# A change to a kernel

A Trainium2 kernel in Tile. Each change is traced through the code before it is run; then its result is given, and at the end why.

## The inputs

From the reference program:

~~~python
D_MODEL = 1024
BATCH = 1
SEQ = 4096
DEPTH = 1
CHUNK = 64
D_MIX = D_MODEL
SB_WIDTH = D_MIX // 2
SB_HEADS = 8
SB_HEAD_DIM = SB_WIDTH // SB_HEADS
SB_BLOCK = 128
HG_WIDTH = D_MIX - SB_WIDTH
HG_EXPAND = 128
HG_HEADS = HG_WIDTH // HG_EXPAND
PLE_DIM = 256
N_GROUPS = 4
EXPERTS_PER_GROUP = 8
N_EXPERTS = N_GROUPS * EXPERTS_PER_GROUP
TOP_K = 2
D_EXPERT = D_MODEL // 2
EPS = 1e-6
IN_COLS = 3 * SB_WIDTH + 4 * HG_WIDTH
kernel_name = "hymba_sb_hgrn2_hmoe_ple"
_drawn_inputs = setup_inputs
def setup_inputs(seed: int = 0) -> dict:
    key = jax.random.key(seed)
    ks = jax.random.split(key, 20)
    f32 = jnp.float32
    def nrm(k, shape, scale):
        return jax.random.normal(k, shape, f32) * scale
    def gain(k, shape):
        return 1.0 + 0.01 * jax.random.normal(k, shape, f32)
    return {
        "x": nrm(ks[0], (BATCH, SEQ, D_MODEL), 1.0),
        "p": nrm(ks[1], (DEPTH, BATCH, SEQ, PLE_DIM), 1.0),
        "attn_norm_w": gain(ks[2], (DEPTH, D_MODEL)),
        "w_in": nrm(ks[3], (DEPTH, D_MODEL, IN_COLS), D_MODEL ** -0.5),
        "sb_norm_w": gain(ks[4], (DEPTH, SB_WIDTH)),
        "hg_lower_bounds": nrm(ks[5], (DEPTH + 1, HG_WIDTH), 0.5),
        "hg_norm_w": gain(ks[6], (DEPTH, HG_WIDTH)),
        "w_out": nrm(ks[7], (DEPTH, D_MIX, D_MODEL), D_MIX ** -0.5),
        "ffn_norm_w": gain(ks[8], (DEPTH, D_MODEL)),
        "w_group_router": nrm(ks[9], (DEPTH, D_MODEL, N_GROUPS), D_MODEL ** -0.5),
        "b_group_router": nrm(ks[10], (DEPTH, N_GROUPS), 0.01),
        "w_expert_router": nrm(ks[11], (DEPTH, D_MODEL, N_EXPERTS), D_MODEL ** -0.5),
        "b_expert_router": nrm(ks[12], (DEPTH, N_EXPERTS), 0.01),
        "w_exp_gate": nrm(ks[13], (DEPTH, N_EXPERTS, D_MODEL, D_EXPERT), D_MODEL ** -0.5),
        "w_exp_up": nrm(ks[14], (DEPTH, N_EXPERTS, D_MODEL, D_EXPERT), D_MODEL ** -0.5),
        "w_exp_down": nrm(ks[15], (DEPTH, N_EXPERTS, D_EXPERT, D_MODEL), D_EXPERT ** -0.5),
        "ple_norm_w": gain(ks[16], (DEPTH, D_MODEL)),
        "w_ple_proj": nrm(ks[17], (DEPTH, PLE_DIM, D_MODEL), PLE_DIM ** -0.5),
        "w_ple_gate": nrm(ks[18], (DEPTH, D_MODEL, D_MODEL), D_MODEL ** -0.5),
        "final_norm_w": gain(ks[19], (D_MODEL,)),
    }
def setup_inputs(seed=0):
    import zlib
    import numpy as np
    out = dict(_drawn_inputs(seed))
    spreads = {}
    factors = {'attn_norm_w': 3.569,
     'sb_norm_w': 14.101,
     'hg_norm_w': 6.247,
     'ffn_norm_w': 3.826,
     'b_group_router': 5.013,
     'b_expert_router': 13.23,
     'ple_norm_w': 64.0,
     'final_norm_w': 32.209}
    for name, (base, spread) in spreads.items():
        noise = np.random.default_rng([zlib.crc32(name.encode()), seed]).standard_normal(out[name].shape)
        drawn = base * np.exp(spread * noise) if base else spread * noise
        out[name] = __import__('jax').numpy.asarray(drawn.astype(out[name].dtype))
    for name, factor in factors.items():
        out[name] = (out[name] * factor).astype(out[name].dtype)
    return out
~~~

## The kernel

This version passes the check below. Parts that the changes do not touch are left out, as marked.

~~~python
from contextlib import ExitStack
import concourse.bass as bass
import concourse.tile as tile
from concourse import mybir
from concourse.masks import make_identity
F32 = mybir.dt.float32
F32R = mybir.dt.float32r
BF = mybir.dt.bfloat16
I32 = mybir.dt.int32
U8 = mybir.dt.uint8
AF = mybir.ActivationFunctionType
OP = mybir.AluOpType
AX = mybir.AxisListType
PSUM = bass.MemoryType.PSUM
DRAM = bass.MemoryType.DRAM
EPS = 1e-6
T = 4096
D = 1024
P = 128
KC = D // P
def weave(main, *sides):
    ev = [((i + 0.5) / len(main), 0, i, f) for i, f in enumerate(main)]
    for j, side in enumerate(sides):
        if isinstance(side, list):
            ev += [(at, j + 1, i, f) for i, (at, f) in enumerate(side)]
            continue
        st, lo, hi = side
        ev += [(lo + (hi - lo) * (i + 0.5) / len(st), j + 1, i, f) for i, f in enumerate(st)]
    ev.sort(key=lambda e: e[:3])
    for e in ev:
        e[3]()
# ... lines 32 to 36 left out
    nc.vector.tensor_scalar(v, ms, scale, eps, op0=OP.mult, op1=OP.add)
# ... lines 38 to 40 left out
    for _ in range(3):
# ... lines 42 to 49 left out
def mm3(nc, out, ph, pl, rh, rl, first=True, last=True):
    nc.tensor.matmul(out, ph, rh, start=first, stop=False)
    nc.tensor.matmul(out, ph, rl, start=False, stop=False)
    nc.tensor.matmul(out, pl, rh, start=False, stop=last)
def consts(tc, nc, pool):
    C = {}
# ... lines 56 to 63 left out
    def __init__(self, nc, pool, raw):
        self.nc, self.pool, self.raw = nc, pool, raw
        self.g = {}
# ... lines 67 to 70 left out
                self.g[key] = [self.pool.tile([P, KC, 512], F32R, name="W", tag="W") for _ in range(2)]
# ... lines 72 to 84 left out
def mix_phase(tc, nc, x, anw, w_in, lbd, mix, qd, kd, vd, atd, C, flag, wp, atp, next_weights):
    with tc.tile_pool(name="gw", bufs=1) as gw, tc.tile_pool(name="r4", bufs=3) as r4p, \
# ... lines 87 to 92 left out
            return r4p.tile([P, 2, 512], F32, name="raw", tag="r4")
        W = Weights(nc, wp, raw)
        X, AT = {}, {}
# ... lines 96 to 114 left out
            def tr(g):
                ps = ptp.tile([P, 2, CH], F32, name="xtp", tag="tp")
                for j in range(2):
                    for b in range(BPC):
                        k = g * 2 + j
                        nc.tensor.transpose(ps[:, j, b * P:(b + 1) * P], X[c][b][:, k * P:(k + 1) * P], C["id"])
                f = tm.tile([P, 2, CH], F32, name="on", tag="on")
                nc.scalar.activation(f, ps, AF.Copy)
                h = AT[c][:, 0, 2 * g:2 * g + 2, :]
                nc.scalar.activation(h, f, AF.Copy)
                nc.vector.tensor_tensor(AT[c][:, 1, 2 * g:2 * g + 2, :], f, h.bitcast(F32), op=OP.subtract)
                nc.sync.dma_start(atd[c][:, g * 512:(g + 1) * 512], f.rearrange("p k t -> p (k t)"))
# ... lines 127 to 146 left out
        for _, f in prep(0):
            f()
        wv = w_in.rearrange("(k p) n -> p k n", p=P)
# ... lines 150 to 168 left out
        for B in LEV:
# ... lines 170 to 196 left out
        ps = {}
# ... lines 198 to 265 left out
                sp = tm.tile([P, 512], F32, name="sp", tag="sp")
# ... lines 267 to 278 left out
                    nc.tensor.transpose(pt[:, j, :], S[h][:, j * P:(j + 1) * P], C["id"])
# ... lines 280 to 294 left out
                    sq = tm.tile([P, 512], F32, name="on", tag="on")
# ... lines 296 to 303 left out
                on = tm.tile([P, NH, HD], F32, name="on", tag="on")
# ... lines 305 to 344 left out
                    sg = tm.tile([P, 512], F32, name="sp", tag="sp")[:, 0:CH]
# ... lines 346 to 367 left out
                nc.vector.tensor_tensor(q["S"], d, C["id"].rearrange("p (o t) -> p o t", o=1).broadcast_to([P, G, P]), op=OP.mult)
# ... lines 369 to 385 left out
                    S["T"] = sm.tile([P, N2], F32, name="hT", tag="hT")
                    nc.vector.tensor_tensor(S["T"], tv[:, :, 0], tv[:, :, 1], op=OP.mult)
# ... lines 388 to 404 left out
                    nc.tensor.matmul(o[:, j, h, :], q["S"][:, g, :], v, start=True, stop=False)
# ... lines 406 to 409 left out
                    nc.vector.scalar_tensor_tensor(state[:, 2 * hp + h, :], state[:, 2 * hp + h, :], S["T"][:, g:g + 1],
                                                   u[:, h, :], op0=OP.mult, op1=OP.add)
            def norm1():
                sq = tm.tile([P, 512], F32, name="on", tag="on")
# ... lines 414 to 419 left out
                on = tm.tile([P, BPC, 2, P], F32, name="on", tag="on")
# ... lines 421 to 434 left out
            nc.tensor.transpose(pt[0:1, :], pmx, C["id"])
# ... lines 436 to 444 left out
        for i, (kind, hp, c) in enumerate(jobs):
# ... lines 446 to 470 left out
        for _, f in post(jobs[-1]):
            f()
        return W
def phase_a_general(tc, nc, mix, qd, kd, vd, C, R):
    flag = nc.values_load(R["aflag"][0:1, 0:1], min_val=0, max_val=1)
    with tc.If(flag > 0):
        with tc.For_i(0, T // P, 1) as iv, tc.tile_pool(name="gw", bufs=1) as gw, tc.tile_pool(name="gs", bufs=2) as gs, \
                tc.tile_pool(name="gp", bufs=2, space=PSUM) as gp:
# ... lines 479 to 510 left out
                    nc.tensor.transpose(aT, sp, C["id"])
# ... lines 512 to 529 left out
CC = 256
CN = T // CC
CB = CC // P
NE, NG, EG = 32, 4, 8
# ... lines 534 to 548 left out
    C.update(pcol=pcol, tri=tri, ones=ones, io=io, ior=ior, tok=tok)
def phase_c(tc, nc, x, mix, fnw, wgr, bgr, wer, ber, h1d, mnd, idtab, C, R, W, wp, atp, filler):
    with tc.tile_pool(name="cw", bufs=1) as cw, tc.tile_pool(name="cst", bufs=2) as cst, \
            tc.tile_pool(name="cx", bufs=4) as cx, \
            tc.tile_pool(name="ch", bufs=3) as chp, tc.tile_pool(name="cs", bufs=2) as cs, \
            tc.tile_pool(name="pj", bufs=3, space=PSUM) as pj, tc.tile_pool(name="ptp", bufs=3, space=PSUM) as ptp, \
            tc.tile_pool(name="pr", bufs=2, space=PSUM) as pr:
# ... lines 556 to 587 left out
            def tr(g):
                if g == 0:
                    at = atp.tile([P, 2, KC, CC], F32R, name="AT", tag="AT")
                    st["h"], st["l"] = at[:, 0], at[:, 1]
                    mt[c] = (st["h"], st["l"])
                ps = ptp.tile([P, 2, CC], F32, name="ctp", tag="tp")
                for j in range(2):
                    for b in range(CB):
                        k = g * 2 + j
                        nc.tensor.transpose(ps[:, j, b * P:(b + 1) * P], ms_[c][b][:, k * P:(k + 1) * P], C["id"])
                h = st["h"][:, g * 2:g * 2 + 2, :]
                nc.scalar.activation(h, ps, AF.Copy)
                nc.vector.tensor_tensor(st["l"][:, g * 2:g * 2 + 2, :], ps, h.bitcast(F32), op=OP.subtract)
# ... lines 601 to 605 left out
        def proj(c):
            ps = {}
            def pp(b, n, part):
                h, l = mt[c]
                if part == 0:
                    ps[0] = pj.tile([P, 512], F32, name="pj", tag="pj")
                if n == 0 and part == 0:
                    h1[c, b] = chp.tile([P, D], F32, name="h1", tag="h1")
                for k in range(part * 4, part * 4 + 4):
                    s = slice(b * P, (b + 1) * P)
                    mm3(nc, ps[0], h[:, k, s], l[:, k, s], W.g["out", n][0][:, k, :], W.g["out", n][1][:, k, :],
                        k == 0, k == KC - 1)
                if part == 1:
                    d = h1[c, b][:, n * 512:(n + 1) * 512]
                    nc.vector.tensor_tensor(d, ps[0], xs[c][b][:, n * 512:(n + 1) * 512], op=OP.add)
                    if n == 1:
                        r0 = c * CC + b * P
                        nc.sync.dma_start(h1d[r0:r0 + P, :], h1[c, b])
            st = [lambda b=b, n=n, part=part: pp(b, n, part) for b in range(CB) for n in range(2) for part in range(2)]
            if c + 2 < CN:
                st.append(lambda: load(c + 2))
            return st
# ... lines 628 to 639 left out
            def tr(b, g):
                if g == 0:
                    S["t", b] = cs.tile([P, KC, P], F32, name="mT", tag="mT")
                    r0 = c * CC + b * P
                    nc.sync.dma_start(mnd[r0:r0 + P, :], S["m", b])
                ps = ptp.tile([P, 4, P], F32, name="mtp", tag="tp")
                for j in range(4):
                    k = g * 4 + j
                    nc.tensor.transpose(ps[:, j, :], S["m", b][:, k * P:(k + 1) * P], C["id"])
                nc.scalar.activation(S["t", b][:, g * 4:g * 4 + 4, :], ps, AF.Copy)
# ... lines 650 to 722 left out
                M = cs.tile([P, CB, 32], BF, name="M", tag="M")
# ... lines 724 to 727 left out
                rp = pr.tile([P, CB + 1, 32], F32, name="rp", tag="pr")
# ... lines 729 to 773 left out
        em, chunks = filler
        fs = em.weights(lambda: cst.tile([P, D], F32, name="craw", tag="craw"),
                        lambda: wp.tile([P, KC, 512], F32R, name="W", tag="W").rearrange("p (a k j) n -> p a k (j n)", a=2, k=2))
        for f in fs:
            f()
        fs = em.steps(chunks, lambda: cx.tile([P, 2, 256], F32, name="mixin", tag="mixin"),
                      lambda: cx.tile([P, 2, 2, 256], F32R, name="cxin", tag="cxin"),
                      lambda: cst.tile([P, 512], F32, name="craw", tag="craw"),
                      lambda: ptp.tile([P, 2, 256], F32, name="ftp", tag="tp"),
                      lambda: pj.tile([P, 512], F32, name="pj", tag="pj"))
        weave(fs, [(0.95 * at, f) for at, f in post(CN - 1)])
FC = 256
FNB = FC // P
class Embed:
    def __init__(self, nc, p_in, wpp, ed, ident):
# ... lines 789 to 804 stand in the diff
            t = alloc_p()
            nc.sync.dma_start(t, self.p[c * FC:(c + 1) * FC, :].rearrange("(b p) d -> p b d", p=P))
            S["p", c] = t
        def tr(c):
            ps = psum_t()
            for k in range(2):
                for b in range(FNB):
                    nc.tensor.transpose(ps[:, k, b * P:(b + 1) * P], S["p", c][:, b, k * P:(k + 1) * P], self.id)
            t = alloc_t()
            nc.scalar.activation(t[:, 0], ps, AF.Copy)
            nc.vector.tensor_tensor(t[:, 1], ps, t[:, 0].bitcast(F32), op=OP.subtract)
            S["t", c] = t
        def mm(c, b, n):
            t, w = S["t", c], self.wt
            ps = psum_e()
# ... lines 820 to 836 stand in the diff
                st += [lambda c=chunks[i - 1], b=b, n=n: mm(c, b, n) for b in range(FNB) for n in range(2)]
        st += [lambda c=chunks[-1], b=b, n=n: mm(c, b, n) for b in range(FNB) for n in range(2)]
        return st
NE = 32
CAPS = [352, 320] + [304] * 5 + [272] * 8 + [256] * 17
BASE = [sum(CAPS[:i]) for i in range(NE + 1)]
NROW = BASE[NE]
MAXCAP = max(CAPS)
NB = 3
FB = 4
MAXOV = 64
YROWS = NROW + MAXOV * P
# ... lines 849 to 855 stand in the diff
        self.shape = shape
        for _ in range(ahead):
            self.next_load()
    def next_load(self):
        if self.nl < len(self.seq):
            t = self.rp.tile([P] + self.shape, F32, name="wraw", tag="wraw")
            self.load(self.seq[self.nl], t)
# ... lines 863 to 879 stand in the diff
    V = nc.vector
    S = {}
    def row(n, dt=F32, p=P, w=NE):
        return pool.tile([p, w], dt, name=n, tag=n)
    def bc(t, inner, n):
        t = t.rearrange("p (n o) -> p n o", o=1) if inner else t.rearrange("p (o n) -> p o n", o=1)
        return t.broadcast_to([P, n, NE])
# ... lines 887 to 896 left out
        S.update(caps=caps, base=base, zr=zr, place=row("oplace"))
    def half(q):
        n = NE // 2
        es = slice(q * n, (q + 1) * n)
# ... lines 901 to 903 left out
        V.tensor_tensor(big, bc(R["key"], False, n), bc(R["key"][:, es], True, n), op=OP.is_gt)
        V.tensor_reduce(pl, big, axis=AX.X, op=OP.add)
# ... lines 906 to 919 left out
        V.tensor_scalar(d, d, float(P), float(NROW), op0=OP.mult, op1=OP.add)
# ... lines 921 to 923 left out
    def over2():
        inc, B = S["inc"][0:MAXOV, :], MAXOV
        ge, g2, tb = row("oge", p=B), row("og2", p=B), row("otb", p=B, w=4)
# ... lines 927 to 937 left out
        ps = ptp.tile([P, 512], F32, name="otp", tag="tp")
        for j in range(2):
            nc.tensor.transpose(ps[0:1, j * B:(j + 1) * B], tb[:, j:j + 1], C["id"][0:B, 0:B])
# ... lines 941 to 943 left out
def token_rows(nc, pool, R, q):
    V = nc.vector
    n = 16
    E = R["eid"].rearrange("p a b -> p (a b)")[:, q * n:(q + 1) * n]
    K = R["rank"].rearrange("p a b -> p (a b)")[:, q * n:(q + 1) * n]
    eq = pool.tile([P, n, NE], F32, name="yeq", tag="yeq")
    big = pool.tile([P, n, NE], F32, name="ybig", tag="ybig")
    V.tensor_tensor(eq, E.rearrange("p (n o) -> p n o", o=1).broadcast_to([P, n, NE]),
                    R["io32"].rearrange("p (o e) -> p o e", o=1).broadcast_to([P, n, NE]), op=OP.is_equal)
    t = [pool.tile([P, n], F32, name=f"yt{j}", tag=f"yt{j}") for j in range(3)]
    for j, m in enumerate(("ebase", "ecap", "edelta")):
        V.tensor_tensor(big, eq, R[m].rearrange("p (o e) -> p o e", o=1).broadcast_to([P, n, NE]), op=OP.mult)
        V.tensor_reduce(t[j], big, axis=AX.X, op=OP.add)
    V.tensor_tensor(t[1], K, t[1], op=OP.is_ge)
    V.tensor_tensor(t[1], t[1], t[2], op=OP.mult)
# ... lines 959 to 975 stand in the diff
        col = dw.tile([NE, 2], F32, name="kcol")
        V.tensor_tensor(kd, R["key"][0:NE, :], C["id"][0:NE, 0:NE], op=OP.mult)
        V.tensor_reduce(col[:, 0:1], kd, axis=AX.X, op=OP.add)
        V.tensor_scalar(kd, R["key"][0:NE, :], col[:, 0:1], None, op0=OP.is_gt)
        V.tensor_reduce(col[:, 1:2], kd, axis=AX.X, op=OP.add)
        V.tensor_scalar(kd, R["io32"][0:NE, :], col[:, 1:2], None, op0=OP.is_equal)
        ps = ptp.tile([P, 512], F32, name="tpi", tag="tp")
# ... lines 983 to 986 left out
        def indices():
            V.tensor_copy(itf, it)
            pi = ptp.tile([P, 512], F32, name="tpi", tag="tp")
            for s in range(NB):
                nc.tensor.matmul(pi[:, s * NE:(s + 1) * NE], itf[:, s * P:(s + 1) * P], kd, start=True, stop=True)
            V.tensor_copy(idx.rearrange("p (e s) -> p e s", s=NB), pi[:, 0:NE * NB].rearrange("p (s e) -> p e s", e=NE))
        seq = [("g", 0, 0)]
        for e in range(NE):
# ... lines 995 to 1003 stand in the diff
            r = bass.ds(reg[e], 1)
            if kind == "g":
                v = t.rearrange("p (k two c) -> p k two c", two=2, c=P)
                for j, w in enumerate((wg, wu)):
                    nc.sync.dma_start(v[:, :, j, :], w[r].rearrange("o (k p) f -> p (o k) f", p=P)[:, :, i * P:(i + 1) * P])
# ... lines 1009 to 1015 stand in the diff
            for s, b in enumerate(blocks(e)):
                t = dx.tile([P, D], F32, name="dxr", tag="dxr")
                nc.gpsimd.indirect_dma_start(
                    out=t[0:b, :], out_offset=None, in_=mnd,
                    in_offset=bass.IndirectOffsetOnAxis(ap=idx[0:b, e * NB + s:e * NB + s + 1], axis=0))
                X[e].append(t)
        def xtr(e, k):
            if k == 0:
                XT[e] = tuple(dt.tile([P, KC, MAXCAP], F32R, name=f"dxt{n}", tag=f"dxt{n}") for n in "hl")
# ... lines 1025 to 1027 left out
                nc.tensor.transpose(ps[:, s * P:s * P + b], X[e][s][0:b, k * P:(k + 1) * P], C["id"][0:b, 0:b])
# ... lines 1029 to 1032 left out
        S = {}
        def gu(e, f, part):
            if f == 0 and part == 0:
                H[e] = tuple(dh.tile([P, FB, MAXCAP], F32R, name=f"dh{n}", tag=f"dh{n}") for n in "hl")
            wh, wl = W.out["g", e, f]
# ... lines 1038 to 1041 left out
                S[j] = pg.tile([P, 512], F32, name="pg", tag="pg")
# ... lines 1043 to 1049 left out
            if part == 3:
# ... lines 1051 to 1056 left out
                hh, hl = H[e]
                nc.scalar.activation(hh[:, f, 0:n], ht, AF.Copy)
                nc.vector.tensor_tensor(hl[:, f, 0:n], ht, hh[:, f, 0:n].bitcast(F32), op=OP.subtract)
        def down(e, n, s):
            wh, wl = (w.rearrange("p (k c) -> p k c", c=512) for w in W.out["d", e, n])
            hh, hl = H[e]
            o = pd.tile([P, 512], F32, name="pdn", tag="pdn")
            b = blocks(e)[s]
            for k in range(FB):
                c = slice(s * P, s * P + b)
                mm3(nc, o[0:b, :], hh[:, k, c], hl[:, k, c], wh[:, k, :], wl[:, k, :], k == 0, k == FB - 1)
            if s == 0:
                W.split_a()
            if s == 1:
                W.split_b()
            y = dy.tile([P, 512], F32, name="dyo", tag="dyo")
            nc.scalar.activation(y[0:b, :], o[0:b, :], AF.Copy)
            r0 = BASE[e] + s * P
            nc.sync.dma_start(yd[r0:r0 + b, n * 512:(n + 1) * 512], y[0:b, :])
        lead = [W.split_a, W.split_b, indices, lambda: gather(0), W.split_a, W.split_b, lambda: gather(1)]
        with tc.tile_pool(name="fl", bufs=2) as fl:
# ... lines 1078 to 1095 stand in the diff
                main += [lambda p=p: gu(e, 0, p) for p in range(4)]
            if e:
                main += [lambda n=n, s=s: down(e - 1, n, s) for n in range(2) for s in range(len(blocks(e - 1)))]
            if e < NE:
                main += [lambda f=f, p=p: gu(e, f, p) for f in (1, 2, 3) for p in range(4)]
            side = []
# ... lines 1102 to 1119 stand in the diff
            nc.sync.dma_start(fn, fnw.rearrange("(k p) -> p k", p=P))
            ix = ow.tile([P, 1], I32, name="oix")
            nc.sync.dma_start(ix, idtab[bass.ds(rr, P), :])
            x = ow.tile([P, D], F32, name="ox")
            nc.gpsimd.indirect_dma_start(out=x, out_offset=None, in_=mnd,
                                         in_offset=bass.IndirectOffsetOnAxis(ap=ix[:, 0:1], axis=0))
            xt = ow.tile([P, KC, P], F32, name="oxt")
            for k in range(KC):
                ps = op.tile([P, P], F32, name="otp", tag="otp")
                nc.tensor.transpose(ps, x[:, k * P:(k + 1) * P], C["id"])
                nc.scalar.activation(xt[:, k, :], ps, AF.Copy, scale=fn[:, k:k + 1])
            ht = ow.tile([P, FB, P], F32, name="oht")
            for f in range(FB):
                pss = []
                for w in (wg, wu):
                    wt = osp.tile([P, KC, P], F32, name="owt", tag="owt")
# ... lines 1136 to 1144 left out
            for n in range(2):
                wt = osp.tile([P, FB, 512], F32, name="owd", tag="owd")
                nc.sync.dma_start(wt, wd[bass.ds(er, 1)].rearrange("o (k p) n -> p (o k) n", p=P)[:, :, n * 512:(n + 1) * 512])
                ps = op.tile([P, 512], F32, name="opd", tag="opd")
                for k in range(FB):
                    nc.tensor.matmul(ps, ht[:, k, :], wt[:, k, :], start=(k == 0), stop=(k == FB - 1))
# ... lines 1151 to 1309 stand in the diff
    nc = tc.nc
    with tc.tile_pool(name="dram", bufs=1, space=DRAM) as dp, tc.tile_pool(name="c", bufs=1) as cp, tc.manual_schedule():
        yd = dp.tile([YROWS, D], F32, name="yd")
        s0 = YROWS - 2 * T
        mix = yd[s0:s0 + T, :]
        qd = yd[s0 + T:s0 + T + 2048, :].rearrange("(r a) d -> r (a d)", a=4)
        kd = yd[s0 + T + 2048:s0 + T + 4096, :].rearrange("(r a) d -> r (a d)", a=4)
        vd = dp.tile([T, 512], F32, name="vd")
        h1d = dp.tile([T, D], F32, name="h1d")
        mnd = dp.tile([T, D], F32, name="mnd")
        idtab = dp.tile([32 * T, 1], I32, name="idtab")
        ed = dp.tile([T, D], F32, name="ed")
        C = consts(tc, nc, cp)
        route_consts(nc, cp, C)
        em = Embed(nc, p[0, 0], w_ple_proj[0], ed, C["id"])
        R = {"scat": []}
# ... lines 1326 to 1328 left out
        R["ypos"] = cp.tile([P, T // P, 2], I32, name="ypos")
# ... lines 1330 to 1336 left out
        with tc.tile_pool(name="W", bufs=6) as wp, tc.tile_pool(name="AT", bufs=2) as atp:
            sc = cp.tile([P, KC], F32, name="osc")
            nc.sync.dma_start(sc[:, 0:4], sb_norm_w[0].rearrange("(k p) -> p k", p=P))
            nc.sync.dma_start(sc[:, 4:8], hg_norm_w[0].rearrange("(k p) -> p k", p=P))
            wo = w_out[0].rearrange("(k p) n -> p k n", p=P)
            def next_weights(W, n):
                return W.steps(("out", n), [wo[:, :, n * 512:(n + 1) * 512]], sc)
            W = mix_phase(tc, nc, x[0], attn_norm_w[0], w_in[0], hg_lower_bounds, mix, qd, kd, vd, atd, C, R["aflag"],
                          wp, atp, next_weights)
# ... lines 1346 to 1355 stand in the diff
def kernel(**inputs):
    import numpy as np
    import concourse.bacc as bacc
    from concourse.bass_utils import run_bass_kernel_spmd
    nc = bacc.Bacc("TRN2", target_bir_lowering=False, num_devices=1)
    arrays, args = {}, []
    for name in _INS:
        a = np.ascontiguousarray(inputs[name])
        arrays[f"in_{name}_dram"] = a
        args.append(nc.dram_tensor(f"in_{name}_dram", a.shape, mybir.dt.from_np(a.dtype), kind="ExternalInput").ap())
    args.append(nc.dram_tensor("out_0_dram", (1, T, D), F32, kind="ExternalOutput").ap())
# ... lines 1367 to 1370 left out
~~~

## The check

Each version is built for the chip and then run in the instruction-level simulator with its race detector on. The run must end, and the outputs must be finite and agree with the reference within bounds. A version can fail by a data race, a semaphore race, a deadlock, NaN or inf, wrong values, a read of memory that it has not written, or a refusal by the build. The simulator fills memory that was never written with NaN and refuses most reads of bytes that still belong to an earlier tile. Tile gives a tile its slot at its first write; tiles of one tag take their slots in the order in which the code first writes them, while other ready work may be reordered; a deadlock over slots is found when the kernel is built.

## Change 1, to the kernel above

~~~diff
--- before.py
+++ after.py
@@ -789,16 +789,17 @@
         self.nc, self.p, self.w, self.ed, self.id = nc, p_in, wpp, ed, ident
     def weights(self, alloc_raw, alloc_w):
         nc = self.nc
-        self.wt = alloc_w()
+        t = alloc_w()
+        self.wt = [(t[:, 0, k, :], t[:, 1, k, :]) for k in range(2)]
         v = self.w.rearrange("(k p) n -> p k n", p=P)
         def one(k):
             r = alloc_raw()
             nc.sync.dma_start(r, v[:, k, :])
-            h = self.wt[:, 0, k, :]
+            h, l = self.wt[k]
             nc.scalar.activation(h, r, AF.Copy)
-            nc.vector.tensor_tensor(self.wt[:, 1, k, :], r, h.bitcast(F32), op=OP.subtract)
+            nc.vector.tensor_tensor(l, r, h.bitcast(F32), op=OP.subtract)
         return [lambda k=k: one(k) for k in range(2)]
-    def steps(self, chunks, alloc_p, alloc_t, alloc_o, psum_t, psum_e):
+    def steps(self, chunks, alloc_p, alloc_t, alloc_o, psum_t, psum_e, ready=None):
         nc = self.nc
         S = {}
         def load(c):
@@ -820,17 +821,19 @@
             s = slice(b * P, (b + 1) * P)
             q = slice(n * 512, (n + 1) * 512)
             for k in range(2):
-                mm3(nc, ps, t[:, 0, k, s], t[:, 1, k, s], w[:, 0, k, q], w[:, 1, k, q], k == 0, k == 1)
+                mm3(nc, ps, t[:, 0, k, s], t[:, 1, k, s], w[k][0][:, q], w[k][1][:, q], k == 0, k == 1)
             o = alloc_o()
             nc.scalar.activation(o, ps, AF.Copy)
             r0 = c * FC + b * P
             nc.sync.dma_start(self.ed[r0:r0 + P, q], o)
         st = []
         chunks = list(chunks)
+        for c, r in zip(chunks, ready or []):
+            S["p", c] = r
         for i, c in enumerate(chunks):
-            if i == 0:
+            if i == 0 and not ready:
                 st.append(lambda c=c: load(c))
-            if i + 1 < len(chunks):
+            if i + 1 < len(chunks) and not ready:
                 st.append(lambda c=chunks[i + 1]: load(c))
             st.append(lambda c=c: tr(c))
             if i:
@@ -849,7 +852,9 @@
 def blocks(i):
     return [min(P, CAPS[i] - s) for s in range(0, CAPS[i], P)]
 class Pieces:
-    def __init__(self, nc, seq, load, rp, sp, ahead, shape):
+    def __init__(self, nc, seq, load, rp, sp, ahead, shape, special):
+        self.special = special
+        self.stop = len(seq) - 1
         self.nc, self.seq, self.load, self.rp, self.sp = nc, seq, load, rp, sp
         self.raw, self.out = {}, {}
         self.nl = self.ns = 0
@@ -863,17 +868,25 @@
             self.raw[self.nl] = t
             self.nl += 1
     def split_a(self):
-        if self.ns < len(self.seq):
+        if self.ns < self.stop:
             t = self.raw[self.ns]
+            kind = self.seq[self.ns][0]
+            if kind in self.special:
+                self.out[self.seq[self.ns]] = self.special[kind][0](t, self.seq[self.ns])
+                return
             h = self.sp.tile([P] + self.shape, F32R, name="wph", tag="wph")
             l = self.sp.tile([P] + self.shape, F32R, name="wpl", tag="wpl")
             self.nc.scalar.activation(h, t, AF.Copy)
             self.out[self.seq[self.ns]] = (h, l)
     def split_b(self):
-        if self.ns < len(self.seq):
+        if self.ns < self.stop:
             t = self.raw.pop(self.ns)
             h, l = self.out[self.seq[self.ns]]
-            self.nc.vector.tensor_tensor(l, t, h.bitcast(F32), op=OP.subtract)
+            kind = self.seq[self.ns][0]
+            if kind in self.special:
+                self.special[kind][1](t, self.seq[self.ns], h, l)
+            else:
+                self.nc.vector.tensor_tensor(l, t, h.bitcast(F32), op=OP.subtract)
             self.ns += 1
             self.next_load()
 def expert_tables(nc, pool, ptp, C, R):
@@ -959,17 +972,17 @@
     V.tensor_tensor(t[0], t[0], t[1], op=OP.add)
     V.tensor_tensor(t[0], t[0], K, op=OP.add)
     V.tensor_copy(R["ypos"].rearrange("p a b -> p (a b)")[:, q * n:(q + 1) * n], t[0])
-def phase_d(tc, nc, wg, wu, wd, fnw, mnd, idtab, yd, C, R, filler):
-    with tc.tile_pool(name="dw", bufs=1) as dw, tc.tile_pool(name="dr", bufs=3) as drp, \
-            tc.tile_pool(name="dsp", bufs=4) as dsp, tc.tile_pool(name="dx", bufs=5) as dx, \
-            tc.tile_pool(name="dt", bufs=2) as dt, \
-            tc.tile_pool(name="pg", bufs=4, space=PSUM) as pg, tc.tile_pool(name="pd", bufs=2, space=PSUM) as pd, \
+def phase_d(tc, nc, wg, wu, wd, fnw, wpp, p, wpg, pnw, mnd, idtab, yd, C, R, filler, last_chunks, drp, dsp, dx):
+    with tc.tile_pool(name="dw", bufs=1) as dw, tc.tile_pool(name="dt", bufs=2) as dt, \
+            tc.tile_pool(name="pd", bufs=2, space=PSUM) as pd, \
             tc.tile_pool(name="ptp", bufs=2, space=PSUM) as ptp, ExitStack() as es:
         V = nc.vector
         it = dw.tile([NE, NB * P], I32, name="idl")
         nc.sync.dma_start(it, idtab.rearrange("(e r) o -> e (r o)", r=T)[:, 0:NB * P])
         fn = dw.tile([P, KC], F32, name="dfn")
         nc.sync.dma_start(fn, fnw.rearrange("(k p) -> p k", p=P))
+        pn = dw.tile([P, KC], F32, name="dpn")
+        nc.sync.dma_start(pn, pnw.rearrange("(k p) -> p k", p=P))
         V.tensor_scalar(R["key"], R["cnt"], 32.0, None, op0=OP.mult)
         V.tensor_tensor(R["key"], R["key"], R["io32"], op=OP.subtract)
         kd = dw.tile([NE, NE], F32, name="kdiag")
@@ -995,9 +1008,22 @@
             if e:
                 seq += [("g", e, 0), ("d", e - 1, 0), ("d", e - 1, 1)]
             seq += [("g", e, f) for f in (1, 2, 3)]
-        seq += [("d", NE - 1, 0), ("d", NE - 1, 1)]
+        seq += [("p",), ("d", NE - 1, 0), ("d", NE - 1, 1)] + [("e", i) for i in range(4)] + [("pp",)]
         reg = {}
         def load(key, t):
+            kind = key[0]
+            if kind == "p":
+                nc.sync.dma_start(t.rearrange("p (k n) -> p k n", k=2), wpp.rearrange("(k p) n -> p k n", p=P))
+                return
+            if kind == "pp":
+                r0 = last_chunks[0] * 256
+                nc.sync.dma_start(t.rearrange("p (a d) -> p a d", d=256),
+                                  p[r0:r0 + 1024, :].rearrange("(a p) d -> p a d", p=P))
+                return
+            if kind == "e":
+                nc.sync.dma_start(t.rearrange("p (k n) -> p k n", k=2),
+                                  wpg.rearrange("(k p) n -> p k n", p=P)[:, 2 * key[1]:2 * key[1] + 2, :])
+                return
             kind, e, i = key
             if e not in reg:
                 reg[e] = nc.values_load(R["ord"][0:1, e:e + 1], engines=[mybir.EngineType.SP], min_val=0, max_val=NE - 1)
@@ -1009,7 +1035,27 @@
             else:
                 nc.sync.dma_start(t.rearrange("p (k c) -> p k c", c=512),
                                   wd[r].rearrange("o (k p) n -> p (o k) n", p=P)[:, :, i * 512:(i + 1) * 512])
-        W = Pieces(nc, seq, load, drp, dsp, 3, [2048])
+        def embed_a(t, key):
+            o = [[dx.tile([P, D], F32R, name="fw", tag="dxr") for _ in range(2)] for _ in range(2)]
+            for k in range(2):
+                nc.scalar.activation(o[k][0], t[:, k * D:(k + 1) * D], AF.Copy)
+            return o
+        def embed_b(t, key, a, b):
+            for k, o in enumerate((a, b)):
+                nc.vector.tensor_tensor(o[1], t[:, k * D:(k + 1) * D], o[0].bitcast(F32), op=OP.subtract)
+        def gate_a(t, key):
+            o = [dsp.tile([P, 2048], F32R, name="wp" + n, tag="wp" + n) for n in "hl"]
+            for j in range(2):
+                q = slice(j * D, (j + 1) * D)
+                k = 2 * key[1] + j
+                nc.scalar.activation(o[0][:, q], t[:, q], AF.Copy, scale=pn[:, k:k + 1])
+            return o
+        def gate_b(t, key, h, l):
+            for j in range(2):
+                q = slice(j * D, (j + 1) * D)
+                k = 2 * key[1] + j
+                nc.vector.scalar_tensor_tensor(l[:, q], t[:, q], pn[:, k:k + 1], h[:, q].bitcast(F32), op0=OP.mult, op1=OP.subtract)
+        W = Pieces(nc, seq, load, drp, dsp, 3, [2048], {"p": (embed_a, embed_b), "e": (gate_a, gate_b)})
         X, XT, H = {}, {}, {}
         def gather(e):
             X[e] = []
@@ -1078,18 +1124,20 @@
             em, chunks = filler
             fs = em.weights(lambda: fl.tile([P, D], F32, name="fraw", tag="fraw"),
                             lambda: fl.tile([P, 2, 2, D], F32R, name="fw", tag="fw", bufs=1))
-            fs += em.steps(chunks, lambda: fl.tile([P, 2, 256], F32, name="fpi", tag="fpi"),
+            fs += em.steps(chunks, lambda: fl.tile([P, 2, 256], F32, name="fpi", tag="fraw"),
                            lambda: fl.tile([P, 2, 2, 256], F32R, name="fpt", tag="fpt"),
                            lambda: fl.tile([P, 512], F32, name="fo", tag="fo"),
                            lambda: ptp.tile([P, 2, 256], F32, name="ftp", tag="tp"),
                            lambda: pd.tile([P, 512], F32, name="fpe", tag="pdn"))
-            weave(fs, [(0.04 + 0.09 * i, f) for i, f in enumerate(lead)])
+            tables = expert_tables(nc, fl, ptp, C, R)
+            weave(fs, [(0.04 + 0.08 * i, f) for i, f in enumerate(lead)], [(0.3 + 0.1 * i, f) for i, f in enumerate(tables)])
+        phase_d_over(tc, nc, wg, wu, wd, fnw, mnd, idtab, yd, C, R)
+        pg = es.enter_context(tc.tile_pool(name="pg", bufs=4, space=PSUM))
         dh = es.enter_context(tc.tile_pool(name="dh", bufs=2))
         dy = es.enter_context(tc.tile_pool(name="dy", bufs=3))
         dyt = es.enter_context(tc.tile_pool(name="dyt", bufs=1))
         for k in range(KC):
             xtr(0, k)
-        tables = expert_tables(nc, dyt, ptp, C, R)
         for e in range(NE + 1):
             main = []
             if e < NE:
@@ -1102,18 +1150,21 @@
             if e + 1 < NE:
                 for k in range(KC):
                     side.append((0.3 + 0.08 * k, lambda k=k: xtr(e + 1, k)))
-            if e == 1:
-                side += [(0.1 + 0.15 * i, f) for i, f in enumerate(tables)]
-            if 2 <= e <= 5:
-                side.append((0.5, lambda: token_rows(nc, dyt, R, e - 2)))
+            if 1 <= e <= 4:
+                side.append((0.5, lambda: token_rows(nc, dyt, R, e - 1)))
+            if e == NE - 1:
+                side.append((0.545, lambda: (W.split_a(), W.split_b())))
+            if e == NE:
+                side.append((0.5, lambda: (W.split_a(), W.split_b())))
             if e + 2 < NE:
                 side.append((0.96, lambda: gather(e + 2)))
             weave(main, side)
+        return W
 def phase_d_over(tc, nc, wg, wu, wd, fnw, mnd, idtab, yd, C, R):
     nov = nc.values_load(R["ovt"][0:1, 2 * MAXOV:2 * MAXOV + 1], min_val=0, max_val=MAXOV)
     with tc.If(nov > 0):
         with tc.For_i(0, nov, 1) as iv, tc.tile_pool(name="ow", bufs=1) as ow, tc.tile_pool(name="os", bufs=2) as osp, \
-                tc.tile_pool(name="op", bufs=2, space=PSUM) as op:
+                tc.tile_pool(name="op", bufs=1, space=PSUM) as op:
             er = nc.values_load(R["ovt"][0:1, bass.ds(iv, 1)], min_val=0, max_val=NE - 1)
             rr = nc.values_load(R["ovt"][0:1, bass.ds(iv + MAXOV, 1)], min_val=0, max_val=NE * 4096 - P)
             fn = ow.tile([P, KC], F32, name="ofn")
@@ -1151,159 +1202,130 @@
                 y = osp.tile([P, 512], F32, name="oy", tag="oy")
                 nc.scalar.activation(y, ps, AF.Copy)
                 nc.sync.dma_start(yd[bass.ds(iv * P + NROW, P), n * 512:(n + 1) * 512], y)
-EC = 256
-EN = T // EC
-EB = EC // P
-def phase_e(tc, nc, h1d, yd, ed, pnw, wpg, fnlw, out, C, R, filler):
-    with tc.tile_pool(name="est", bufs=2) as est, tc.tile_pool(name="ehp", bufs=8) as ehp, \
-            tc.tile_pool(name="eyp", bufs=8) as eyp, tc.tile_pool(name="et", bufs=2) as et, \
-            tc.tile_pool(name="ew", bufs=1) as ew, tc.tile_pool(name="es", bufs=2) as es, \
+def phase_e(tc, nc, h1d, yd, ed, fnlw, out, C, R, W, drp, dx, filler):
+    NB_ = T // P
+    with tc.tile_pool(name="ew", bufs=1) as ew, tc.tile_pool(name="et", bufs=3) as et, \
+            tc.tile_pool(name="es", bufs=2) as es, tc.tile_pool(name="ehp", bufs=6) as ehp, \
+            tc.tile_pool(name="eyp", bufs=6) as eyp, \
             tc.tile_pool(name="pj", bufs=3, space=PSUM) as pj, tc.tile_pool(name="pe", bufs=2, space=PSUM) as pe, \
-            tc.tile_pool(name="ptp", bufs=3, space=PSUM) as ptp, ExitStack() as stk:
-        sc = ew.tile([P, KC], F32, name="epn")
-        nc.sync.dma_start(sc, pnw.rearrange("(k p) -> p k", p=P))
+            tc.tile_pool(name="ptp", bufs=3, space=PSUM) as ptp:
         fw = ew.tile([P, D], F32, name="efw")
-        nc.sync.dma_start(fw, fnlw.rearrange("(o n) -> o n", o=1).broadcast_to([P, D]))
-        whi = ew.tile([P, KC, D], F32R, name="ewhi")
-        wlo = ew.tile([P, KC, D], F32R, name="ewlo")
-        L = {}
-        def hload(c):
-            L[c] = []
-            for b in range(EB):
-                r0 = c * EC + b * P
-                h = ehp.tile([P, D], F32, name="eh", tag="eh")
-                nc.sync.dma_start(h, h1d[r0:r0 + P, :])
-                L[c].append([h, None, None])
-        def yload(c):
-            for b in range(EB):
-                tb = c * EC // P + b
-                ys = []
-                for j in range(2):
-                    y = eyp.tile([P, D], F32, name="ey", tag="ey")
-                    nc.gpsimd.indirect_dma_start(out=y, out_offset=None, in_=yd,
-                                                 in_offset=bass.IndirectOffsetOnAxis(ap=R["ypos"][:, tb, j:j + 1], axis=0))
-                    ys.append(y)
-                L[c][b][1] = ys
-        def eload(c):
-            for b in range(EB):
-                e = eep.tile([P, D], F32, name="ee", tag="ee")
-                r0 = c * EC + b * P
-                nc.sync.dma_start(e, ed[r0:r0 + P, :])
-                L[c][b][2] = e
-        TT = {}
-        M = {}
-        def comb(c, b):
-            h, ys, _ = L[c][b]
-            G = R["gate"][:, c * EB + b, :]
+        H, Y, E, TT, M, O = {}, {}, {}, {}, {}, {}
+        def hload(i):
+            H[i] = ehp.tile([P, D], F32, name="eh", tag="eh")
+            nc.sync.dma_start(H[i], h1d[i * P:(i + 1) * P, :])
+        def yload(i):
+            Y[i] = []
             for j in range(2):
-                nc.vector.scalar_tensor_tensor(h, ys[j], G[:, j:j + 1], h, op0=OP.mult, op1=OP.add)
-            if b == 0:
-                M["ms"] = es.tile([P, 2 * EB], F32, name="ems", tag="ems")
-            nc.scalar.activation(ys[0], h, AF.Square, accum_out=M["ms"][:, b:b + 1])
-        def fstat(c):
-            for b in range(EB):
-                j = est.tile([P, D], F32, name="eraw", tag="eraw")
-                nc.scalar.activation(j, L[c][b][0], AF.Square, accum_out=M["ms"][:, EB + b:EB + b + 1])
+                y = eyp.tile([P, D], F32, name="ey", tag="ey")
+                nc.gpsimd.indirect_dma_start(out=y, out_offset=None, in_=yd,
+                                             in_offset=bass.IndirectOffsetOnAxis(ap=R["ypos"][:, i, j:j + 1], axis=0))
+                Y[i].append(y)
+        def eload(i):
+            t = dx.tile([P, D], F32R, name="ee", tag="dxr")
+            E[i] = t.bitcast(F32)
+            nc.sync.dma_start(E[i], ed[i * P:(i + 1) * P, :])
+        def comb(i):
+            G = R["gate"][:, i, :]
+            for j in range(2):
+                nc.vector.scalar_tensor_tensor(H[i], Y[i][j], G[:, j:j + 1], H[i], op0=OP.mult, op1=OP.add)
+        def sums(i):
+            M["ms"] = es.tile([P, 2], F32, name="ems", tag="ems")
+            nc.scalar.activation(Y[i][0], H[i], AF.Square, accum_out=M["ms"][:, 0:1])
+        def fsums(i):
+            nc.scalar.activation(O[i], H[i], AF.Square, accum_out=M["ms"][:, 1:2])
         def newton(lo, hi):
-            M["r"] = es.tile([P, 2 * EB], F32, name="ers", tag="ers")
+            M["r"] = es.tile([P, 2], F32, name="ers", tag="ers")
             rsqrt_newton(nc, es, M["r"][:, lo:hi], M["ms"][:, lo:hi], 1.0 / D, EPS, "enr")
-        def scale(c):
-            for b in range(EB):
-                h, ys, _ = L[c][b]
-                nc.vector.tensor_scalar(ys[1], h, M["r"][:, b:b + 1], None, op0=OP.mult)
-        def tr(c, g):
+        def scale(i):
+            nc.scalar.activation(Y[i][1], H[i], AF.Copy, scale=M["r"][:, 0:1])
+        def tr(i, g):
             if g == 0:
-                TT[c] = [et.tile([P, KC, EC], F32R, name=f"et{n}", tag=f"et{n}") for n in "hl"]
-            ps = ptp.tile([P, 2, EC], F32, name="etp", tag="tp")
-            for j in range(2):
-                for b in range(EB):
-                    k = g * 2 + j
-                    nc.tensor.transpose(ps[:, j, b * P:(b + 1) * P], L[c][b][1][1][:, k * P:(k + 1) * P], C["id"])
-            t = TT[c]
-            h = t[0][:, g * 2:g * 2 + 2, :]
+                TT[i] = [et.tile([P, KC, P], F32R, name=f"et{n}", tag=f"et{n}") for n in "hl"]
+            ps = ptp.tile([P, 4, P], F32, name="etp", tag="tp")
+            for j in range(4):
+                k = g * 4 + j
+                nc.tensor.transpose(ps[:, j, :], Y[i][1][:, k * P:(k + 1) * P], C["id"])
+            h = TT[i][0][:, g * 4:g * 4 + 4, :]
             nc.scalar.activation(h, ps, AF.Copy)
-            nc.vector.tensor_tensor(t[1][:, g * 2:g * 2 + 2, :], ps, h.bitcast(F32), op=OP.subtract)
-        def put(c, b):
-            h = L[c][b][0]
-            o = est.tile([P, D], F32, name="eraw", tag="eraw")
-            nc.vector.scalar_tensor_tensor(o, h, M["r"][:, EB + b:EB + b + 1], fw, op0=OP.mult, op1=OP.mult)
-            r0 = c * EC + b * P
-            nc.sync.dma_start(out[r0:r0 + P, :], o)
-        wv = wpg.rearrange("(k p) n -> p k n", p=P)
-        def wsteps(k):
-            raw = est.tile([P, D], F32, name="eraw", tag="eraw")
-            nc.sync.dma_start(raw, wv[:, k, :])
-            nc.scalar.activation(whi[:, k, :], raw, AF.Copy, scale=sc[:, k:k + 1])
-            nc.vector.scalar_tensor_tensor(wlo[:, k, :], raw, sc[:, k:k + 1], whi[:, k, :].bitcast(F32), op0=OP.mult, op1=OP.subtract)
-        with tc.tile_pool(name="fl", bufs=2) as fl:
-            em, chunks = filler
-            pre = em.weights(lambda: est.tile([P, D], F32, name="eraw", tag="eraw"),
-                             lambda: fl.tile([P, 2, 2, D], F32R, name="fw", tag="fw", bufs=1))
-            for f in pre:
-                f()
-            fs = em.steps(chunks, lambda: est.tile([P, 2, 256], F32, name="eraw", tag="eraw"),
-                          lambda: fl.tile([P, 2, 2, 256], F32R, name="fpt", tag="fpt"),
-                          lambda: fl.tile([P, 512], F32, name="fo", tag="fo", bufs=1),
-                          lambda: ptp.tile([P, 2, 256], F32, name="ftp", tag="tp"),
-                          lambda: pe.tile([P, 512], F32, name="fpe", tag="pe"))
-            hload(0)
-            yload(0)
-            hload(1)
-            yload(1)
-            p0 = [lambda: comb(0, 0), lambda: comb(0, 1), lambda: newton(0, EB), lambda: scale(0)]
-            p0 += [lambda g=g: tr(0, g) for g in range(4)]
-            p0 += [lambda: comb(1, 0), lambda: comb(1, 1), lambda: newton(0, EB), lambda: scale(1)]
-            side = [(0.02 + 0.05 * k, lambda k=k: wsteps(k)) for k in range(KC)]
-            side += [(0.45 + 0.04 * i, f) for i, f in enumerate(p0)]
-            weave(fs, side)
-        eep = stk.enter_context(tc.tile_pool(name="eep", bufs=4))
-        eload(0)
-        hload(2)
-        yload(2)
-        def proj(c):
+            nc.vector.tensor_tensor(TT[i][1][:, g * 4:g * 4 + 4, :], ps, h.bitcast(F32), op=OP.subtract)
+        def otile(i):
+            if i % 2 == 0:
+                M["o"] = drp.tile([P, 2048], F32, name="eo", tag="wraw")
+            O[i] = M["o"][:, (i % 2) * D:(i % 2 + 1) * D]
+        def put(i):
+            nc.vector.scalar_tensor_tensor(O[i], H[i], M["r"][:, 1:2], fw, op0=OP.mult, op1=OP.mult)
+            if i % 2:
+                nc.sync.dma_start(out[(i - 1) * P:(i + 1) * P, :].rearrange("(b p) d -> p b d", p=P),
+                                  M["o"].rearrange("p (b d) -> p b d", b=2))
+        def proj(i):
             ps = {}
-            def pp(b, n, part):
-                th, tl = TT[c]
-                s = slice(b * P, (b + 1) * P)
+            def pp(n, part):
+                th, tl = TT[i]
                 q = slice(n * 512, (n + 1) * 512)
                 if part == 0:
                     ps["g"] = pj.tile([P, 512], F32, name="pj", tag="pj")
-                for k in range(part * 4, part * 4 + 4):
-                    mm3(nc, ps["g"], th[:, k, s], tl[:, k, s], whi[:, k, q], wlo[:, k, q], k == 0, k == KC - 1)
-                if part == 1:
-                    h, _, e = L[c][b]
+                for k in (2 * part, 2 * part + 1):
+                    wh, wl = W.out["e", part]
+                    s = slice(k % 2 * D + n * 512, k % 2 * D + n * 512 + 512)
+                    mm3(nc, ps["g"], th[:, k, :], tl[:, k, :], wh[:, s], wl[:, s], k == 0, k == KC - 1)
+                if part == 3:
                     g = es.tile([P, 512], F32, name="eg", tag="eg")
                     nc.scalar.activation(g, ps["g"], AF.Sigmoid)
-                    nc.vector.tensor_tensor(g, g, e[:, q], op=OP.mult)
-                    nc.gpsimd.tensor_tensor(h[:, q], h[:, q], g, op=OP.add)
-            st = [lambda b=b, n=n, part=part: pp(b, n, part) for b in range(EB) for n in range(2) for part in range(2)]
-            return st
-        for c in range(EN):
+                    nc.vector.tensor_tensor(g, g, E[i][:, q], op=OP.mult)
+                    nc.gpsimd.tensor_tensor(H[i][:, q], H[i][:, q], g, op=OP.add)
+            return [lambda n=n, part=part: pp(n, part) for n in range(2) for part in range(4)]
+        for i in range(3):
+            hload(i)
+            yload(i)
+        nc.sync.dma_start(fw, fnlw.rearrange("(o n) -> o n", o=1).broadcast_to([P, D]))
+        em, chunks = filler
+        praw = W.raw[len(W.seq) - 1].rearrange("p (c b d) -> p c b d", b=2, d=256)
+        fs = em.steps(chunks, None, lambda: et.tile([P, KC, P], F32R, name="eth", tag="eth")
+                      .rearrange("p (x k b) t -> p x k (b t)", x=2, k=2),
+                      lambda: es.tile([P, 512], F32, name="eg", tag="eg"),
+                      lambda: ptp.tile([P, 2, 256], F32, name="ftp", tag="tp"),
+                      lambda: pe.tile([P, 512], F32, name="fpe", tag="pe"),
+                      ready=[praw[:, c] for c in range(len(chunks))])
+        p0 = []
+        for i in range(2):
+            p0 += [lambda i=i: comb(i), lambda i=i: sums(i), lambda: newton(0, 1), lambda i=i: scale(i)]
+        side = [(0.1, lambda: (W.split_a(), W.split_b())), (0.2, lambda: (W.split_a(), W.split_b()))]
+        side += [(0.45 + 0.06 * k, f) for k, f in enumerate(p0)] + [(0.94, lambda: tr(0, 0)), (0.97, lambda: tr(0, 1))]
+        weave(fs, side)
+        eload(0)
+        eload(1)
+        hload(3)
+        for i in range(NB_):
             st = []
-            A, B, Z = c + 2 < EN, c + 1 < EN, c > 0
+            A, B, Z = i + 2 < NB_, i + 1 < NB_, i > 0
+            if i + 3 < NB_:
+                st.append((0.03, lambda: yload(i + 3)))
+            if i + 4 < NB_:
+                st.append((0.8, lambda: hload(i + 4)))
+            if i + 2 < NB_:
+                st.append((0.3, lambda: eload(i + 2)))
             if A:
-                st += [(0.02, lambda: comb(c + 2, 0)), (0.08, lambda: comb(c + 2, 1))]
+                st += [(0.02, lambda: comb(i + 2)), (0.1, lambda: sums(i + 2))]
+            elif Z:
+                st.append((0.02, lambda: M.update(ms=es.tile([P, 2], F32, name="ems", tag="ems"))))
             if Z:
-                if not A:
-                    st += [(0.02, lambda: M.update(ms=es.tile([P, 2 * EB], F32, name="ems", tag="ems")))]
-                st += [(0.14, lambda: fstat(c - 1))]
+                st += [(0.12, lambda: otile(i - 1)), (0.13, lambda: fsums(i - 1))]
             if A or Z:
-                st += [(0.3, lambda: newton(0 if A else EB, 2 * EB if Z else EB))]
+                st.append((0.4, lambda: newton(0 if A else 1, 2 if Z else 1)))
             if A:
-                st += [(0.4, lambda: scale(c + 2))]
+                st.append((0.5, lambda: scale(i + 2)))
+            if Z:
+                st.append((0.6, lambda: put(i - 1)))
             if B:
-                st += [(0.2 + 0.2 * g, lambda g=g: tr(c + 1, g)) for g in range(4)]
-                st += [(0.25, lambda: eload(c + 1))]
-            if Z:
-                st += [(0.45 + 0.08 * b, lambda b=b: put(c - 1, b)) for b in range(EB)]
-            if c + 3 < EN:
-                st += [(0.6, lambda: (hload(c + 3), yload(c + 3)))]
-            weave(proj(c), st)
-        M["ms"] = es.tile([P, 2 * EB], F32, name="ems", tag="ems")
-        fstat(EN - 1)
-        newton(EB, 2 * EB)
-        for b in range(EB):
-            put(EN - 1, b)
+                st += [(0.3 + 0.3 * g, lambda g=g: tr(i + 1, g)) for g in range(2)]
+            weave(proj(i), st)
+        i = NB_ - 1
+        M["ms"] = es.tile([P, 2], F32, name="ems", tag="ems")
+        otile(i)
+        fsums(i)
+        newton(1, 2)
+        put(i)
 def trunk(tc, x, p, attn_norm_w, w_in, sb_norm_w, hg_lower_bounds, hg_norm_w, w_out, ffn_norm_w, w_group_router,
           b_group_router, w_expert_router, b_expert_router, w_exp_gate, w_exp_up, w_exp_down, ple_norm_w, w_ple_proj,
           w_ple_gate, final_norm_w, out):
@@ -1346,10 +1368,11 @@
             phase_a_general(tc, nc, mix, qd, kd, vd, C, R)
             phase_c(tc, nc, x[0], mix, ffn_norm_w[0], w_group_router[0], b_group_router[0], w_expert_router[0],
                     b_expert_router[0], h1d, mnd, idtab, C, R, W, wp, atp, (em, range(0, 5)))
-        ex = (w_exp_gate[0], w_exp_up[0], w_exp_down[0], ffn_norm_w[0], mnd, idtab, yd, C, R)
-        phase_d(tc, nc, *ex, (em, range(5, 11)))
-        phase_d_over(tc, nc, *ex)
-        phase_e(tc, nc, h1d, yd, ed, ple_norm_w[0], w_ple_gate[0], final_norm_w, out[0], C, R, (em, range(11, 16)))
+        with tc.tile_pool(name="dr", bufs=3) as drp, tc.tile_pool(name="dsp", bufs=4) as dsp, tc.tile_pool(name="dx", bufs=5) as dx:
+            W = phase_d(tc, nc, w_exp_gate[0], w_exp_up[0], w_exp_down[0], ffn_norm_w[0], w_ple_proj[0], p[0, 0], w_ple_gate[0],
+                        ple_norm_w[0], mnd, idtab, yd, C, R, (em, range(5, 12)), range(12, 16), drp, dsp, dx)
+            em.wt = W.out["p",]
+            phase_e(tc, nc, h1d, yd, ed, final_norm_w, out[0], C, R, W, drp, dx, (em, range(12, 16)))
 _INS = ["x", "p", "attn_norm_w", "w_in", "sb_norm_w", "hg_lower_bounds", "hg_norm_w", "w_out", "ffn_norm_w",
         "w_group_router", "b_group_router", "w_expert_router", "b_expert_router", "w_exp_gate", "w_exp_up",
         "w_exp_down", "ple_norm_w", "w_ple_proj", "w_ple_gate", "final_norm_w"]
~~~

### Trace

1. The hunks in order.
   - `Embed.weights`/`steps`/`mm`: `self.wt` becomes two (h, l) pairs, and `ready` may supply preloaded inputs.
   - `Pieces`: adds `special` handlers and `stop = len(seq) - 1`.
   - `phase_d`: takes outer pools `dr` (3), `dsp` (4) and `dx` (5); opens `pg` late; adds `pn` and the sequence pieces `p`, `e` 0..3 and `pp`.
   - Filler in phase_d: `fpi` moves to tag `fraw`, and the tables move into pool `fl`.
   - `phase_d_over`: called before the expert loop, with `op` at bufs=1.
   - `token_rows`: moves to e=1..4. Two extra splits are added.
   - `phase_e`: rewritten for 32 blocks of 128 rows. The trunk passes filler chunks 5..11 and 12..15.

2. Embed weights. `t[:, 0, k, :]` and `t[:, 1, k, :]` are the same regions as before. `mm` reads `w[k][0][:, q]`, that is [128,512]. For the last filler, `em.wt = W.out["p",]`. `embed_a` returns [[h0,l0],[h1,l1]], and `split_b` unpacks two pairs into `embed_b`, which writes `o[1]` of each. `mm` looks up `self.wt` at call time, after the trunk has set it. Names and shapes agree.

3. Piece indices. The expert part holds 4 + 31*6 = 190 pieces, 0..189. Then p=190, d31,0=191, d31,1=192, e0..e3=193..196, pp=197, so `stop`=197. Does anything split pp? No: `self.ns < self.stop` blocks it, and its raw tile stays in `self.raw[197]`. Loads run three ahead, so pp is loaded when ns becomes 195, after the e1 split.

4. Split counts. The lead splits two pieces. Each `down` does one (s=0 a, s=1 b). The splits of `gu` are on lines left out; the old total of 192 uses fits one per f. In e=31 the main list has 4+4+12 = 20 items. The side at 0.545 falls between item 10 (0.525) and item 11 (0.575), that is, between parts 2 and 3 of gu(31,1). Could it cut an a/b pair in half? Only if the left-out lines put split_b in part 3; they are not printed. Taking one whole split by part 2: gu(31,1) splits 189, the extra 190, gu(31,2) 191, gu(31,3) 192, down(31,0) 193, the extra at 0.5 in e=32 (between 0.375 and 0.625) 194, down(31,1) 195. Phase_e at 0.1 splits 196, and at 0.2 it is a no-op. All four gate pieces exist before `proj(0)`, and pp is loaded before `W.raw[len(W.seq) - 1]` is read.

5. Slots of dsp. Four wph/wpl slots: e0 and d31,1 are live when e1 is taken; e2 takes another. e3 needs the slot of d31,1, whose last reader is down(31,1), already written out. Afterwards e0..e3 hold all four and nothing else asks for one. There is no cycle.

6. Slots of dx, five of [128,1024]. Do the four embed tiles collide with gathers? The last is gather(31), issued in e=29 with two tiles and read by xtr(31,k) in e=30. Embed tiles are requested in e=31, so every X tile has a past last reader. In phase_e, `eload(0)` follows the weave holding all `mm` calls, and each iteration keeps at most three E tiles. The F32R tile viewed as F32 is written whole by the DMA and read by VectorE in that view.

7. The dr pool. pp holds one slot until the last filler transpose, while `otile(0)` is requested in iteration 1, so three slots suffice. `otile(i-1)` makes a new tile for even index and takes the second half for odd. put(1) stores rows 0..255 after both halves are written. The last trip is otile(31), fsums(31), put(31), storing rows 3840..4095, with `M["o"]` still the tile of 30.

8. pp layout: r0 = 12*256 = 3072, eight blocks of 256 columns fill 2048. `praw[:, c]` is [128,2,256] and chunk 12 takes blocks 0 and 1. The eth view has x=2, k=2, b=2 and merges b,t to 256 contiguous. `ed` rows 3072..4095 come from here; chunks 0..4 and 5..11 cover the rest.

9. phase_e H and Y. At 0.8 of iteration i live H are i..i+3 plus the new i+4, with i-1 released by put at 0.6: six suffice. At 0.03 yload(i+3) needs the pair of Y[i], whose last reader was tr(i,1) one iteration earlier. At i=0, tr(0,0) and tr(0,1) come in the prelude weave at 0.94 and 0.97. The GpSimd queue holds this gather ahead of the adds of proj(i), but the gather waits only for earlier work.

10. Statistics. `sums(i+2)` at 0.1 makes ms and writes column 0, `fsums(i-1)` at 0.13 writes column 1, and newton is at 0.4. At i=0 only (0,1) is read. At i=30 and 31 ms comes from `M.update` and only (1,2) is read. No unwritten column is read. fsums and put of block i-1 follow both GpSimd adds of proj(i-1), and the tile dependency covers the engine crossing.

11. Gate product. k=2*part and 2*part+1, `W.out["e", part]`, offset k%2*1024+n*512. gate_a scales the same row block by `pn[:, k]`, with k=2*key[1]+j. start is at k=0 and stop at k=7, one bank per group. The Trainium skill's PSUM page says a `first_mm` clears the whole bank; each group has its own bank tile, so no other sum is hit.

12. PSUM. Filler: pd 2 + ptp 2. Over: four remain. With bufs=2 the old pool fitted eight banks, so it has at most four tags; at bufs=1 it needs at most four. `otp` is serial and so is `opd`. Does the `pss` pair share one tag? Then one slot would deadlock if a reader of the first product also needs the second; its tile lines 1136 to 1144 are left out, so this stays undecided. Main loop: 2+2+4 = 8. phase_e: 3+2+3 = 8.

13. Tables in fl. All closures run before fl closes and before phase_d_over loads `ovt`, which the old code also read after phase_d's pools closed. The homes of `ebase`, `ecap` and `edelta` are on left-out lines; if they sat in the tables' pool, token_rows at e=1 would use them after that pool has closed. Nothing printed says so. `ypos` is in `cp` and all four quarters are done by e=4.

14. Early overflow. It reads mnd and idtab and writes yd from NROW. s0 equals NROW, so it overwrites `mix`, whose readers in phase_c come earlier. Main experts write only below NROW. The order of the two does not matter to values.

15. SBUF. The filler stage has dr 24K, dsp 64K, dx 20K, dt 44K, dw about 4K and fl about 36K plus tables at two buffers. Sharing `fraw` returns 4K, which pays for part of the tables. The total with `cp` is near the limit but cannot be formed. phase_e: 108+4+24+about 4+24+24 = about 188K. The two `fraw` slots serve load i+1 after tr(i-1), so no cycle arises.

16. Weighing. Nothing printed fails. The remaining exposures, largest first, are the tag of the `pss` pair at bufs=1, the space of fl, and the place of gu's split. The riskiest new access is the shared `dxr` slot for embed weights; it closes by `if e + 2 < NE` on the gather, which ends gathers at 31 before the embed split. The forecast is a pass.

Verdict before the run: it passes the check (chance of passing: 73 in 100).

### Result

The version deadlocked.

~~~text
DeadlockException: Deadlock detected!
Tile dxr_25426 (needed by I-25429, InstDMACopy from kernel.py::1064) is waiting for a slot of tag 'dxr' (without tag= or offset=, a tile's tag is its name) of pool 'dx' (bufs=5); all of that tag's slots are held by dxr_25261, dxr_25265, dxr_25269, dxr_25418, dxr_25422.
If the tiles on a line above must be live at the same time, raise bufs= for their tag or give some of them another tag.
  line 1390, in kernel: with tile.TileContext(nc) as tc:
~~~

## Trying a fix

The message says that `dxr_25426`, a gather's destination, gets no slot while five `dxr` tiles are held. `CAPS` starts 352, 320, so `gather(0)` takes three tiles (25261, 25265, 25269) and `gather(1)` three more: 25418, 25422 and the waiting 25426. The first three are released only by `xtr(0, k)`. The change set `phase_d_over(...)` between `lead` and those calls. Its `tc.If` is scheduled as one unit and inside `tc.manual_schedule()` keeps its written place, so the sixth gather has to precede it and `xtr(0, k)` has to follow it: a cycle. A repair has to leave at most five gathered tiles before the `If`. Issuing `gather(1)` after `xtr(0, k)` does so, keeps the early overflow and `bufs=5`, and needs no SBUF. Advancing `xtr(0, k)` instead would rest on its left-out lines.

~~~diff
--- before.py
+++ after.py
@@ -1120,5 +1120,5 @@
             r0 = BASE[e] + s * P
             nc.sync.dma_start(yd[r0:r0 + b, n * 512:(n + 1) * 512], y[0:b, :])
-        lead = [W.split_a, W.split_b, indices, lambda: gather(0), W.split_a, W.split_b, lambda: gather(1)]
+        lead = [W.split_a, W.split_b, indices, lambda: gather(0), W.split_a, W.split_b]
         with tc.tile_pool(name="fl", bufs=2) as fl:
             em, chunks = filler
@@ -1139,4 +1139,5 @@
         for k in range(KC):
             xtr(0, k)
+        gather(1)
         for e in range(NE + 1):
             main = []
~~~

Three `dxr` tiles now cross the `If`. Their readers precede `gather(1)` in code, so its three tiles find two free slots and one released by `xtr(0, k)`. `X[1]` exists before `xtr(1, k)` in iteration 0, and the order from `gather(2)` on is unchanged. No space is added. The main risk is a fault hidden behind this one: the overflow pool at `bufs=1` deadlocks if both `pss` tiles share a tag and a reader of the first also needs the second. That line is left out, so a pass is likely but not sure. Chance of passing: 70 in 100.

The patched version passed the check.

The run confirms the cure in the build and simulator, not on a chip: `gather(1)` now stands after the `If` and after its releases. It gives up starting that gather under the filler. "A repair has to leave at most five gathered tiles before the `If`" is too strict: six may precede it if `xtr(0, k)` does too. The `pss` forecast guessed at left-out lines; no such deadlock appeared. Neither hunk was tested alone.

## Why change 1 failed

The rule is slot arithmetic from the code plus the atomic `If` block of Tile, which inside `tc.manual_schedule()` keeps its written place: there a slot request written before the block cannot wait for a release written after it. In the kernel above, `gather(1)` in `lead` already asked for more tiles than were free, but `phase_d_over` came after all of `phase_d`. No `If` then stood between the request and the `xtr(0, k)` loop.

On a chip. The build stops while the instructions are being ordered, so no program exists and nothing reaches a chip.

The trace in hindsight. Step 6 stopped short, though what it counted holds. It asked "Do the four embed tiles collide with gathers?" and counted only the end of the expert loop and `phase_e`. The gathers in `lead` were never counted: 3 + 3 tiles against five slots, although `CAPS` and `blocks` are printed.

Step 14 looked at the moved `phase_d_over` and closed with "The order of the two does not matter to values". That holds for values, but it left unchecked what the `If` block now separates. Listing slot requests before the block and releases after it would have shown the cycle before the run.

Step 16 says "Nothing printed fails", which is false: the printed lines hold the cycle. It chose the right tag but the wrong use of it, closing by `if e + 2 < NE`. Steps 12 and 13 left two doubts, the `pss` pair at `bufs=1` and the tables' pool. The patched version keeps both arrangements and passes, so neither fails the check.

To carry over. When a change moves a `tc.If` block between existing steps inside `tc.manual_schedule()`, count for each tag the tiles requested but not yet released before it against `bufs`, and check that no request before the block depends on a release written after it.
